# A change to a kernel

A Trainium2 kernel in raw Bass. Each change is traced through the code before it is run; then its result is given, and at the end why.

## The inputs

From the reference program:

~~~python
D_MODEL = 1024
BATCH = 1
SEQ = 512
DEPTH = 1
DEC_BATCH = 1
DEC_SEQ = 64
PAST_LEN = 512
CHUNK = 64
WINDOW = 128
WIN_CHUNKS = WINDOW // CHUNK
ATTN_HEADS = 8
ATTN_KV_HEADS = 2
ATTN_GROUP = ATTN_HEADS // ATTN_KV_HEADS
ATTN_HEAD_DIM = 64
RET_HEADS = 4
RET_KEY_DIM = 128
RET_VALUE_DIM = 256
RET_ROPE_BASE = 10000.0
FFN_HIDDEN = ((8 * D_MODEL + 3 * 256 - 1) // (3 * 256)) * 256
PLE_DIM = 256
NORM_EPS = 1e-6
GN_EPS = 1e-5
IN_SIZES = (ATTN_HEADS * ATTN_HEAD_DIM, ATTN_KV_HEADS * ATTN_HEAD_DIM, ATTN_KV_HEADS * ATTN_HEAD_DIM,
            RET_HEADS * RET_KEY_DIM, RET_HEADS * RET_KEY_DIM, RET_HEADS * RET_VALUE_DIM,
            RET_HEADS * RET_VALUE_DIM, D_MODEL, D_MODEL)
D_IN = sum(IN_SIZES)
kernel_name = 'swa_sink_retention_hybrid_stream_step'
_drawn_inputs = setup_inputs
def setup_inputs(seed: int = 0) -> dict:
    key = jax.random.key(seed)
    ks = jax.random.split(key, 24)
    f32 = jnp.float32
    n_win = min(WINDOW, PAST_LEN)
    def nrm(k, shape, scale):
        return jax.random.normal(k, shape, f32) * scale
    def gain(k):
        return 1.0 + nrm(k, (DEPTH, D_MODEL), 0.01)
    return {
        'x_prompt': nrm(ks[0], (BATCH, SEQ, D_MODEL), 1.0),
        'x_sample': nrm(ks[1], (DEC_BATCH, DEC_SEQ, D_MODEL), 1.0),
        'p_prompt': nrm(ks[2], (DEPTH, BATCH, SEQ, PLE_DIM), 1.0),
        'p_sample': nrm(ks[3], (DEPTH, DEC_BATCH, DEC_SEQ, PLE_DIM), 1.0),
        'cache_attn_k': nrm(ks[4], (DEPTH, DEC_BATCH, n_win, ATTN_KV_HEADS, ATTN_HEAD_DIM), 1.0),
        'cache_attn_v': nrm(ks[5], (DEPTH, DEC_BATCH, n_win, ATTN_KV_HEADS, ATTN_HEAD_DIM), 1.0),
        'state_ret': nrm(ks[6], (DEPTH, DEC_BATCH, RET_HEADS, RET_KEY_DIM, RET_VALUE_DIM), 0.5),
        'g_mix_pre': gain(ks[7]),
        'w_in': nrm(ks[8], (DEPTH, D_MODEL, D_IN), D_MODEL ** -0.5),
        'attn_sinks': nrm(ks[9], (DEPTH, ATTN_HEADS), 1.0),
        'w_branch_attn': nrm(ks[10], (DEPTH, ATTN_HEADS * ATTN_HEAD_DIM, D_MODEL), (ATTN_HEADS * ATTN_HEAD_DIM) ** -0.5),
        'w_branch_ret': nrm(ks[11], (DEPTH, RET_HEADS * RET_VALUE_DIM, D_MODEL), (RET_HEADS * RET_VALUE_DIM) ** -0.5),
        'w_out': nrm(ks[12], (DEPTH, D_MODEL, D_MODEL), D_MODEL ** -0.5),
        'g_mix_post': gain(ks[13]),
        'g_ffn_pre': gain(ks[14]),
        'w_ffn_gate': nrm(ks[15], (DEPTH, D_MODEL, FFN_HIDDEN), D_MODEL ** -0.5),
        'w_ffn_up': nrm(ks[16], (DEPTH, D_MODEL, FFN_HIDDEN), D_MODEL ** -0.5),
        'w_ffn_down': nrm(ks[17], (DEPTH, FFN_HIDDEN, D_MODEL), FFN_HIDDEN ** -0.5),
        'g_ffn_post': gain(ks[18]),
        'w_ple_proj': nrm(ks[19], (DEPTH, PLE_DIM, D_MODEL), PLE_DIM ** -0.5),
        'w_ple_gate': nrm(ks[20], (DEPTH, D_MODEL, D_MODEL), D_MODEL ** -0.5),
    }
def setup_inputs(seed=0):
    import zlib
    import numpy as np
    out = dict(_drawn_inputs(seed))
    spreads = {}
    factors = {'g_mix_pre': 3.462,
     'attn_sinks': 8.0,
     'g_mix_post': 6.909,
     'g_ffn_pre': 7.156,
     'g_ffn_post': 8.0}
    for name, (base, spread) in spreads.items():
        noise = np.random.default_rng([zlib.crc32(name.encode()), seed]).standard_normal(out[name].shape)
        drawn = base * np.exp(spread * noise) if base else spread * noise
        out[name] = __import__('jax').numpy.asarray(drawn.astype(out[name].dtype))
    for name, factor in factors.items():
        out[name] = (out[name] * factor).astype(out[name].dtype)
    return out
~~~

## The kernel

This version passes the check below. Parts that the changes do not touch are left out, as marked.

~~~python
from contextlib import ExitStack
import numpy as np
import concourse.bass as bass
from concourse import mybir
F32 = mybir.dt.float32
F32R = mybir.dt.float32r
ALU = mybir.AluOpType
ACT = mybir.ActivationFunctionType
P = 128
D = 1024
SEQ, DEC = 512, 64
ROWS = SEQ + DEC
# ... lines 13 to 15 left out
KD = D // P
HEADS, KV, HD = 8, 2, 64
GROUP = HEADS // KV
# ... lines 19 to 21 left out
FFN = 2816
FT = FFN // P
# ... lines 24 to 43 left out
U_OUT, J_OUT = U_MRG2 + 8, J_MRG2 + 8
# ... lines 45 to 114 left out
PLAIN = 3
QUART = KD // 2 * P
HT, HP = 3, HALF // 3
PRODUCTS = 7
# ... lines 119 to 121 left out
PA0, PS1, PS2, PA1, PS4, PS3, PB1 = range(PRODUCTS)
# ... lines 123 to 126 left out
def event_order():
# ... lines 128 to 135 left out
        order += [("prod", i, t) for i in tiles if i >= PLAIN for t in range(PRODUCTS)]
# ... lines 137 to 139 left out
    return order + split("gate", range(4)) + both("gate", range(4, KD))
def use_order():
    order = [("out", c) for c in range(KD)] + [("ffn", n) for n in range(2 * PLAIN)]
    for g, tiles in enumerate(GROUPS):
        order += [("prod", i, t) for i in tiles if i >= PLAIN for t in range(PRODUCTS)]
        order += [("down", KD * g + c) for c in range(KD)]
    return order + [("gate", c) for c in range(KD)]
EVENTS = event_order()
EVENT = {e: n + 1 for n, e in enumerate(EVENTS)}
def last_event(u):
    return EVENT[u] if u[0] == "prod" else EVENT[u + (1,)]
def weight_places():
    quarter, made, freed = {}, {}, {}
# ... lines 153 to 161 stand in the diff
        q += size
    return quarter, made, freed
QUARTER, MADE, FREED = weight_places()
def raw_places():
    place, count, freed = {}, {}, {}
    used = [U_OUT - 1, U_OUT, 0, 0]
# ... lines 168 to 174 stand in the diff
        place[u], count[u], freed[u] = s, 32 * loads[s], used[s]
        used[s] = MADE[("prod", u[1], PRODUCTS - 1)] if u[0] == "prod" else MADE[u]
        r += 1
    return place, count, freed
RAW, LOADS, RAW_FREED = raw_places()
def bank_turns():
# ... lines 181 to 183 left out
    for e in EVENTS:
        if e[0] == "prod":
# ... lines 186 to 207 left out
def encoder_layer(nc, x_p, x_s, p_p, p_s, cache_k, cache_v, state_in, g_mix_pre, w_in, sinks_in,
                  w_ba, w_br, w_out, g_mix_post, g_ffn_pre, w_fg, w_fu, w_fd, g_ffn_post, w_pp, w_pg,
                  table_in, scratch, y_p, y_s, k_p, v_p, r_p, k_s, v_s, r_s):
    with ExitStack() as ctx:
        base = (nc.sbuf_base + 63) // 64 * 64
        cursor = [base]
        def place(name, shape, dt=F32, at=None):
            size = int(np.prod(shape[1:])) * 4
            if at is None:
                at = cursor[0]
                cursor[0] += (size + 31) // 32 * 32
            assert at + size <= nc.sbuf_usable_end, (name, at + size, nc.sbuf_usable_end)
            return nc.alloc_sbuf_tensor_at(name, shape, dt, offset=at)
        def sem(name):
            return ctx.enter_context(nc.semaphore(name))
        tab = place("tab", [P, T_COLS])
        rot = place("rot", [P, 2, ROWS])
        ident = tab[:, T_ID:T_ID + P]
# ... lines 226 to 233 stand in the diff
        zt = place("zt", [P, 2, ROWS])
        ta = place("ta", [P, ROWS])
        tb = place("tb", [P, ROWS])
        ph_at = cursor[0]
# ... lines 238 to 260 left out
        cursor[0] = f_at
# ... lines 262 to 297 left out
        yh = place("yh", [P, KD, ROWS], F32R, at=c_at)
        ml = place("ml", [P, KD, ROWS], F32R, at=e_at)
        yl = place("yl", [P, KD, ROWS], F32R, at=d_at)
# ... lines 301 to 305 left out
        fl_at = fh_at + f_tiles * ROWS * 4
        fh = place("fh", [P, f_tiles, ROWS], F32R, at=fh_at)
        fl = place("fl", [P, f_tiles, ROWS], F32R, at=fl_at)
# ... lines 309 to 316 stand in the diff
        whi_p = place("whi_p", [P, KP, D], F32R)
        wlo_p = place("wlo_p", [P, KP, D], F32R)
        cursor[0] = fh_at
        yt = place("yt", [P, 2, HALF])
        y_row = place("y_row", [P, 4, HT, P])
# ... lines 322 to 327 stand in the diff
        cursor[0] = base + P * 4
        sqacc = place("sqacc", [P, ROWS])
        sq_out = place("sq_out", [P, 2, HALF])
        sq_at = cursor[0]
        sq_res = place("sq_res", [P, 3, HALF])
        assert cursor[0] <= base + (T_COLS + 2 * ROWS) * 4
        kept = place("kept", [P, 4, HALF], at=kept_at)
# ... lines 335 to 347 left out
        cache_in = sem("cache_in")
        loaded = [sem(f"loaded{s}") for s in range(4)]
# ... lines 350 to 355 stand in the diff
        init_done = sem("init_done")
        gain_t, gain_ready, sinks_ready = sem("gain_t"), sem("gain_ready"), sem("sinks_ready")
# ... lines 358 to 378 left out
        sq_ready, sq_added, sqr_ready, sqr_added = sem("sq_ready"), sem("sq_added"), sem("sqr_ready"), sem("sqr_added")
# ... lines 380 to 386 left out
        gate_ready, u3_ready, f_ready, f_hi, f_lo = (
            sem("gate_ready"), sem("u3_ready"), sem("f_ready"), sem("f_hi"), sem("f_lo"))
# ... lines 389 to 403 left out
        wpg_v = w_pg[0].rearrange("(k p) n -> p k n", p=P)
# ... lines 405 to 412 left out
        def raw_of(s):
            return raw[:, s, :] if s < 2 else raw2[:, s - 2, :]
        def hi_of(q):
# ... lines 416 to 421 stand in the diff
            return ap.rearrange("p (h n) -> p h n", h=2)
        block = ctx.enter_context(nc.Block())
        @block.sync
        def _(sp):
            def load(vs, parts):
                v, s = vs
                wait(sp, lo_ready, 2 * v + s - 1)
                assert len(parts) == 2
                for dst, src in parts:
                    sp.dma_start(dst, src).then_inc(loaded[s], 16)
# ... lines 432 to 444 left out
            def x_quarter(q):
# ... lines 446 to 448 left out
                sp.dma_start(x_row[0:DEC, RT - 1, cols], x_s[0][:, cols]).then_inc(x_in[q], 16)
# ... lines 450 to 473 left out
            def load_two(u, view, col, k0=0, ks=KD):
                s = RAW[u]
                if u in (("out", 2), ("out", 3)):
                    sp.wait_ge(unit_done, U_OUT)
                else:
                    sp.wait_ge(lo_ready, RAW_FREED[u])
                slot = raw_of(s).rearrange("p (k n) -> p k n", n=P)
                first = (ks + 1) // 2
                sp.dma_start(slot[:, 0:first, :], view[:, k0:k0 + first, col:col + P]).then_inc(loaded[s], 16)
                sp.dma_start(slot[:, first:ks, :], view[:, k0 + first:k0 + ks, col:col + P]).then_inc(loaded[s], 16)
            for c in range(4):
                load_two(("out", c), wo_v, P * c)
            sp.wait_ge(m_ready, KD)
            for k in range(KP):
                sp.dma_start(raw_p[:, k, :], wpp_v[:, k, :]).then_inc(ple_in, 16)
            for c in range(4, KD):
                load_two(("out", c), wo_v, P * c)
            for n in range(2 * PLAIN):
                load_two(("ffn", n), (wfg_v, wfu_v)[n % 2], P * (n // 2))
            for g, tiles in enumerate(GROUPS):
                for i in tiles:
                    if i >= PLAIN:
                        load_two(("prod", i, 0), wfg_v, P * i)
# ... lines 497 to 504 stand in the diff
                if h == 0:
                    sp.dma_start(y_p[0][0:HALF, at].rearrange("(i p) n -> p i n", p=HP), y_row[0:HP, q, :, :]
                                 ).then_inc(y_out[q], 16)
                else:
                    whole = HALF + 2 * HP
                    sp.dma_start(y_p[0][HALF:whole, at].rearrange("(i p) n -> p i n", p=HP), y_row[0:HP, q, 0:2, :]
                                 ).then_inc(y_out[q], 16)
                    sp.dma_start(y_p[0][whole:SEQ, at], y_row[0:SEQ - whole, q, 2, :]).then_inc(y_out[q], 16)
                    sp.dma_start(y_s[0][:, at], y_row[SEQ - whole:HP, q, 2, :]).then_inc(y_out[q], 16)
            for q in range(4):
                sp.wait_ge(y_out[q], Y_SENT[q])
        @block.tensor
        def _(pe):
# ... lines 518 to 527 left out
            def run_unit(vs, wa, rhs, ks=KD, k0=0, first=True, last=True, ready=None,
# ... lines 529 to 532 left out
                pe.wait_ge(lo_ready, 2 * v + s + 1)
# ... lines 534 to 549 left out
            def run_pair(units, jobs, rhs, ready, lag, before=None, tail=None):
                for step in range(KD + lag):
                    for n, k in ((0, step), (1, step - lag)):
# ... lines 553 to 559 left out
                        if k == 0:
                            wait(pe, acc_free[a], w)
                            pe.wait_ge(lo_ready, 2 * v + s + 1)
# ... lines 563 to 598 left out
            run_pair((unit(U_KV), unit(U_KV + 1)), (unit(J_KV), unit(J_KV + 1)), (xh, xl),
                     ready=lambda k: pe.wait_ge(xl_ready, k + 1), lag=3,
                     before=lambda k: x_transposes(k + 3) if 0 < k < KD - 3 else None, tail=first_factor)
# ... lines 602 to 731 left out
            seen = [0]
            def done(ins, e):
                seen[0] += 1
# ... lines 735 to 740 stand in the diff
                return hi[:, s % 2, at:at + P], lo[:, s % 2, at:at + P]
            def triple(e, weights, x_h, x_l, first, last):
                (w_h, w_l), bank = weights, bank_of(e)
# ... lines 744 to 746 left out
            def open_bank(e):
# ... lines 748 to 750 left out
                elif b == PB1:
# ... lines 752 to 757 left out
            def half_unit(kind, c, h, x_h, x_l, ks=KD, ready=None, hooks={}):
                e = (kind, c, h)
                pe.wait_ge(lo_ready, MADE[(kind, c)])
# ... lines 761 to 769 left out
            def several(kind, jobs, x_h, x_l, ks=KD, ready=None, hooks={}):
                for k in range(ks):
                    if ready is not None:
                        ready(k)
                    for c, h in jobs:
                        e = (kind, c, h)
                        if k == 0:
                            pe.wait_ge(lo_ready, MADE[(kind, c)])
                            open_bank(e)
                        ins = triple(e, weight((kind, c), k), x_h[:, k, cols(h)], x_l[:, k, cols(h)], k == 0, k == ks - 1)
                        if k == ks - 1:
                            done(ins, e)
                    if k in hooks:
                        hooks[k]()
            def half_sums_of(h, ready):
                pe.wait_ge(*ready)
                for i in range(HT):
                    at = h * HALF + i * HP
                    ins = nc.tensor.matmul(side[h][0:HP, HALF + i:HALF + i + 1], sqacc[:, at:at + HP], ones[:, 0:1],
                                           start=True, stop=True)
                ins.then_inc(half_sums[h], 1)
            def half_factor(h, n):
                pe.wait_ge(half_rstd[h], n + 1)
                for i in range(HT):
                    ins = nc.tensor.matmul(side[h][:, i * HP:(i + 1) * HP],
                                           rstd[0:HP, HT * h + i:HT * h + i + 1].to_broadcast([HP, P]),
                                           ident[0:HP, 0:HP], start=True, stop=True)
                ins.then_inc(half_bcast[h], 1)
            several("out", ((0, 0), (0, 1)), yh, ml, ready=lambda k: pe.wait_ge(m_lo, k + 1))
# ... lines 799 to 828 left out
            several("ffn", [(n, 0) for n in range(4)], yh, yl, ready=lambda k: pe.wait_ge(y_lo, k + 1))
            ple_units(range(PLE_FIRST, KD))
            several("ffn", ((0, 1), (1, 1)), yh, yl, ready=lambda k: pe.wait_ge(y_lo, KD + k + 1))
# ... lines 832 to 840 left out
            def product(i, t):
                e = ("prod", i, t)
                pe.wait_ge(lo_ready, MADE[e])
                if i == PLAIN and t in (PS1, PS2, PS3, PB1):
                    pe.wait_ge(t_lo, (PS1, PS2, PS3, PB1).index(t) + 1)
# ... lines 846 to 850 left out
            def f_wait(i):
                pe.wait_ge(f_lo, (3, 4, 6)[i] if i < PLAIN else PLAIN + i + 1)
            for g, tiles in enumerate(GROUPS):
# ... lines 854 to 858 left out
                several("down", ((c0, 0), (c0, 1)), fh, fl, ks, ready=lambda k: f_wait(tiles[k]))
                for c in range(c0 + 1, c0 + (KD if g < 2 else 4)):
                    for h in range(2):
                        half_unit("down", c, h, fh, fl, ks)
            for c in range(c0 + 4, c0 + KD):
                half_unit("down", c, 0, fh, fl, ks)
            half_unit("down", c0 + 4, 1, fh, fl, ks, hooks={4: lambda: half_sums_of(0, (sq_added, 24))})
            half_unit("down", c0 + 5, 1, fh, fl, ks, hooks={1: lambda: half_factor(0, 2)})
            half_unit("down", c0 + 6, 1, fh, fl, ks)
            half_unit("down", c0 + 7, 1, fh, fl, ks)
            def y_transposes(n):
                pe.wait_ge(y_ready, n + 1)
                wait(pe, y_rows, n - 1)
                for i in range(HT):
                    ins = nc.tensor.transpose(side[n % 2][0:HP, i * P:(i + 1) * P],
# ... lines 874 to 881 stand in the diff
                                                             5: lambda: y_transposes(3)})
            half_unit("gate", 4, 0, yh, yl, hooks={1: lambda: y_transposes(4), 4: lambda: y_transposes(5)})
            half_unit("gate", 4, 1, yh, yl, hooks={1: lambda: y_transposes(6), 3: lambda: y_transposes(7),
                                                   5: lambda: y_transposes(8)})
            for c in range(5, KD):
                for h in range(2):
                    half_unit("gate", c, h, yh, yl, hooks={4: lambda: y_transposes(2 * c + h - 1)})
# ... lines 889 to 891 left out
        def _(act):
            def split_hi(vs, n=KD * P):
                v, s = vs
                act.wait_ge(loaded[s], 32 * (v + 1))
                wait(act, unit_done, 2 * v + s - 1)
                nc.scalar.activation(whi[:, s, 0:n], raw[:, s, 0:n], ACT.Copy).then_inc(hi_ready, 1)
# ... lines 898 to 922 left out
            def row_factor(n):
                act.wait_ge(bcast_done, n + 1)
                nc.scalar.activation(rb[:, :], small[:, 0:ROWS], ACT.Copy).then_inc(rb_ready, 1)
# ... lines 926 to 928 left out
            for k in range(KP):
                act.wait_ge(xt_copied, KD + k + 1)
                nc.scalar.activation(ph[:, k, :], (ta, tb)[k][:, :], ACT.Copy).then_inc(ph_ready, 1)
# ... lines 932 to 934 left out
            nc.scalar.activation(va[0:DEC, RT, :], att[0:DEC, SEQ:SEQ + P], ACT.Copy).then_inc(va_rows, 1)
            nc.scalar.activation(k_row[:, 0, :], small[:, 1024:1152], ACT.Copy)
            nc.scalar.activation(k_row[0:DEC, 1, :], small[0:DEC, 1152:1280], ACT.Copy).then_inc(kv_rows, 1)
            split_hi(unit(U_HEAD))
            split_hi(unit(U_HEAD + 1))
            def att_piece(piece, g, b):
# ... lines 941 to 948 left out
                elif piece == "B":
                    if 0 in tiles:
                        act.wait_ge(att_t, n + 1)
                        nc.scalar.activation(prob_t[:, 0, 0:GROUP * nq], att[:, 0:GROUP * nq], ACT.Copy).then_inc(att_t0, 1)
                    else:
                        act.sem_inc(att_t0, 1)
                elif piece == "C":
# ... lines 956 to 958 left out
                    nc.scalar.activation(o_att[64 * g:64 * g + 64, :, span(P * b, nq)], src, ACT.Copy).then_inc(att_out, 1)
            def head_job(t, h):
                w, a = unit(J_HEAD + t, 6, h)
                if t in (0, 2):
# ... lines 963 to 967 left out
                    nc.scalar.activation(tb[64:128, :], zt[0:64, a, :], ACT.Copy).then_inc(swap_ready, 1)
# ... lines 969 to 1000 left out
            def gate(w, a, dst):
# ... lines 1002 to 1008 left out
            nc.scalar.activation(v_st[:, 0, :], cva[:, :], ACT.Copy).then_inc(cache_staged, 1)
            def branch_parts(tiles):
                for k in tiles:
                    dst, src = (ah[:, k, :], o_att[:, k, :]) if k < GROUP else \
                        (rh[:, k - GROUP, :], o_ret[:, k - GROUP, :])
                    nc.scalar.activation(dst, src, ACT.Copy).then_inc(branch_hi, 1)
# ... lines 1015 to 1036 left out
            def merged(c):
                act.wait_ge(m_ready, c + 1)
                settled()
                nc.scalar.activation(yh[:, span(c, 1), :].rearrange("p a n -> p (a n)"), ta[:, :], ACT.Copy).then_inc(m_hi, 1)
            with act.Fori(0, 4) as c:
                for n in range(4):
# ... lines 1043 to 1046 left out
                    if n >= 2:
                        w, a = unit(J_MRG + n, 4, c)
                        act.wait_ge(m_ready, c + 1)
                        gate(w, a, sig[:, span(c, 1), n - 2, :].rearrange("p a n -> p (a n)"))
            with act.Fori(0, 3) as c:
# ... lines 1052 to 1057 stand in the diff
                elif u in (("out", 2), ("out", 3)):
                    act.wait_ge(unit_done, U_OUT)
                elif FREED[u] > 0:
                    act.wait_ge(pe_done, FREED[u])
                q = QUARTER[u]
                dst = hi_of(q)
                if u[0] != "prod":
                    n = (down_tiles(u[1]) if u[0] == "down" else KD) * P
                    act.wait_ge(loaded[RAW[u]], LOADS[u])
                    nc.scalar.activation(dst[:, 0:n], raw_of(RAW[u])[:, 0:n], ACT.Copy).then_inc(hi_ready, 1)
                elif u[2] in (PA0, PA1, PB1):
                    part = ("prod", u[1], 1 if u[2] == PB1 else 0)
                    act.wait_ge(loaded[RAW[part]], LOADS[part])
                    at = 0 if u[2] == PA0 else QUART
                    nc.scalar.activation(dst[:, 0:QUART], raw_of(RAW[part])[:, at:at + QUART], ACT.Copy).then_inc(hi_ready, 1)
                else:
                    act.wait_ge(s_ready, 4 * (u[1] - PLAIN) + S_STEP[u[2]] + 1)
                    nc.scalar.activation(dst[:, 0:QUART], s_sum[:, S_STEP[u[2]], :], ACT.Copy).then_inc(hi_ready, 1)
# ... lines 1076 to 1080 left out
            def out_tile(c, h):
                e = ("out", c, h)
                act.wait_ge(pe_done, EVENT[e])
# ... lines 1084 to 1086 left out
                else:
                    n = SQUARES.index((c, h))
                    wait(act, sq_added, n - 1)
                    dst = sq_out[:, n % 2, :]
                nc.scalar.activation(dst, bank_of(e), ACT.Square).then_inc(bank_read[BANK[e]], 1)
            for c in range(4):
# ... lines 1093 to 1095 left out
                if c == 1:
                    act.wait_ge(ple_in, 32)
                    for k in range(KP):
                        nc.scalar.activation(whi_p[:, k, :], raw_p[:, k, :], ACT.Copy).then_inc(ple_hi, 1)
# ... lines 1100 to 1107 left out
            def y_high(k, h, src, n, ready):
                act.wait_ge(ready, n + 1)
                nc.scalar.activation(yh[:, k, cols(h)], src[:, k, cols(h)], ACT.Copy).then_inc(y_hi, 1)
            def ple_tile(c, h):
                e = ("ple", c, h)
                act.wait_ge(pe_done, EVENT[e])
                nc.scalar.activation(proj[:, c, cols(h)], bank_of(e), ACT.Copy).then_inc(bank_read[BANK[e]], 1)
# ... lines 1115 to 1144 left out
            def gate_silu(i, h):
                e = ("ffn", 2 * i, h)
                act.wait_ge(pe_done, EVENT[e])
                if i > 0:
                    before = ("ffn", 2 * i - 1, h)
                    act.wait_ge(bank_read[BANK[before]], TURN[before] + 1)
                nc.scalar.activation(tb[:, cols(h)], bank_of(e), ACT.Silu).then_inc(bank_read[BANK[e]], 1)
            def f_half(i, h):
                e = ("ffn", 2 * i + 1, h)
                act.wait_ge(bank_read[BANK[e]], TURN[e] + 1)
                nc.scalar.activation(fh[:, i, cols(h)], ta[:, cols(h)], ACT.Copy).then_inc(f_hi, 1)
            def t_high(t):
                act.wait_ge(t_ready, 4)
                nc.scalar.activation(th[:, t], t_full(t), ACT.Copy).then_inc(t_hi, 1)
# ... lines 1159 to 1186 left out
            def copy_out(e, dst):
                act.wait_ge(pe_done, EVENT[e])
                nc.scalar.activation(dst, bank_of(e), ACT.Copy).then_inc(bank_read[BANK[e]], 1)
            def f_high(i):
                act.wait_ge(f_ready, i - PLAIN + 1)
                nc.scalar.activation(fh[:, i - GROUPS[group_of(i)][0], :], ta[:, :], ACT.Copy).then_inc(f_hi, 1)
            def product_out(i, t, first, last):
# ... lines 1194 to 1202 left out
                if t == PS3:
                    for p in (PA1, PS4):
                        gate = ("prod", i, p)
                        act.wait_ge(bank_read[BANK[gate]], TURN[gate] + 1)
# ... lines 1207 to 1226 left out
            def down_square(c, h):
                e = ("down", 2 * KD + c, h)
# ... lines 1229 to 1231 left out
                else:
                    n = SQUARES.index((c, h))
                    act.wait_ge(sq_added, len(SQUARES) + max(n - 1, 0))
                    dst = sq_out[:, n % 2, :]
                nc.scalar.activation(dst, wd[:, c, cols(h)], ACT.Square).then_inc(sq_ready, 1)
            for c in range(4):
# ... lines 1238 to 1259 stand in the diff
                y_high(k, 1, res2, KD + k, res_done)
            def gate_out(n):
                e = Y_ORDER[n]
                act.wait_ge(pe_done, EVENT[e])
# ... lines 1264 to 1270 stand in the diff
                nc.scalar.activation(y_row[0:HP, n % 4, :, :].rearrange("p i n -> p (i n)"), side[n % 2][0:HP, 0:HT * P],
                                     ACT.Copy).then_inc(y_rows, 1)
            for n in range(4):
# ... lines 1274 to 1288 left out
        def _(dve):
            def settled():
                dve.sem_inc(dve_passed, 1)
            def split_lo(vs, n=KD * P):
                v, s = vs
                dve.wait_ge(hi_ready, 2 * v + s + 1)
                nc.vector.tensor_tensor(wlo[:, s, 0:n], raw[:, s, 0:n], whi[:, s, 0:n].bitcast(F32),
                                        ALU.subtract).then_inc(lo_ready, 1)
# ... lines 1297 to 1306 left out
            for k in range(KD + 1):
# ... lines 1308 to 1310 left out
                if k > 0:
                    dve.wait_ge(xt_copied, k)
                    dve.wait_ge(xh_ready, k)
                    nc.vector.scalar_tensor_tensor(xl[:, k - 1, :], x_t[:, k - 1, :], gains[:, k - 1:k],
                                                   xh[:, k - 1, :].bitcast(F32), ALU.mult, ALU.subtract).then_inc(xl_ready, 1)
# ... lines 1316 to 1344 left out
            for k in range(KP):
                dve.wait_ge(xt_copied, KD + k + 1)
                dve.wait_ge(ph_ready, k + 1)
                nc.vector.tensor_tensor(pl[:, k, :], (ta, tb)[k][:, :], ph[:, k, :].bitcast(F32),
                                        ALU.subtract).then_inc(pl_ready, 1)
# ... lines 1350 to 1400 left out
            def ret_piece(piece, c, r, slot):
# ... lines 1402 to 1426 left out
                elif piece == "N":
                    dve.wait_ge(ret_grstd, n + 1 + CREDIT)
                    dve.wait_ge(ret_C, n + 1 + CREDIT - earlier_use(c))
                    nc.vector.tensor_scalar(o_norm[:, c % 2, :], ret_o, moments[:, 0:1], grstd[:, 0:1],
                                            ALU.subtract, ALU.mult).then_inc(ret_norm, 1)
                elif piece == "C":
# ... lines 1433 to 1436 left out
                    gate = gr[:, span(slot, 1), :, at:at + size].rearrange("p a e n -> p (a e) n")
                    nc.vector.tensor_tensor(dst, src, gate, ALU.mult).then_inc(ret_gated, 1)
# ... lines 1439 to 1482 left out
            def branch_parts(tiles):
                for k in tiles:
                    dst, hi, src = (al[:, k, :], ah[:, k, :], o_att[:, k, :]) if k < GROUP else \
                        (rl[:, k - GROUP, :], rh[:, k - GROUP, :], o_ret[:, k - GROUP, :])
                    dve.wait_ge(branch_hi, k + 1)
                    nc.vector.tensor_tensor(dst, src, hi.bitcast(F32), ALU.subtract).then_inc(branch_lo, 1)
# ... lines 1489 to 1501 left out
            def gated(u, j, per, c, n, slot, col):
# ... lines 1503 to 1505 left out
                gate = sig[:, span(slot, 1), n, :].rearrange("p a (h n) -> p (a h) n", h=2)
                nc.vector.tensor_tensor(halves((tb, mb)[n][:, :]), acc_of(a), gate, ALU.mult).then_inc(acc_free[a], 1)
# ... lines 1508 to 1511 left out
            def merged_lo(c):
                dve.wait_ge(m_hi, c + 1)
                dst = ml[:, span(c, 1), :].rearrange("p a n -> p (a n)")
                hi = yh[:, span(c, 1), :].bitcast(F32).rearrange("p a n -> p (a n)")
                nc.vector.tensor_tensor(dst, ta[:, :], hi, ALU.subtract).then_inc(m_lo, 1)
# ... lines 1517 to 1539 left out
                w1, a1 = unit(J_MRG2 + 1, 2, c)
                merge_sum(c + 4, w1, a1)
                merged_lo(c + 4)
# ... lines 1543 to 1548 stand in the diff
                dst, high = lo_of(q), hi_of(q).bitcast(F32)
                if u[0] != "prod":
                    n = (down_tiles(u[1]) if u[0] == "down" else KD) * P
                    src = raw_of(RAW[u])
                else:
                    n = QUART
                    if u[2] in (PA0, PA1):
                        src = raw_of(RAW[("prod", u[1], 0)])[:, (0 if u[2] == PA0 else QUART):]
                    elif u[2] == PB1:
                        src = raw_of(RAW[("prod", u[1], 1)])[:, QUART:]
                    else:
                        src = s_sum[:, S_STEP[u[2]], :]
                nc.vector.tensor_tensor(dst[:, 0:n], src[:, 0:n], high[:, 0:n], ALU.subtract).then_inc(lo_ready, 1)
            for c in range(2, 4):
                lo(("out", c))
            def add_square(c, h):
# ... lines 1565 to 1567 left out
                wait(dve, sq_added, n)
                nc.vector.tensor_tensor(sqacc[:, cols(h)], sqacc[:, cols(h)], sq_out[:, n % 2, :], ALU.add).then_inc(sq_added, 1)
            for c in range(4):
# ... lines 1571 to 1573 left out
                if c == 2:
                    for k in range(KP):
                        dve.wait_ge(ple_hi, k + 1)
                        nc.vector.tensor_tensor(wlo_p[:, k, :], raw_p[:, k, :], whi_p[:, k, :].bitcast(F32),
                                                ALU.subtract).then_inc(ple_lo, 1)
# ... lines 1579 to 1601 left out
            def y_low(k, h, src, m):
                dve.wait_ge(y_hi, 2 * KD * m + KD * h + k + 1)
                nc.vector.tensor_tensor(yl[:, k, cols(h)], src[:, k, cols(h)], yh[:, k, cols(h)].bitcast(F32),
                                        ALU.subtract).then_inc(y_lo, 1)
# ... lines 1606 to 1652 left out
            def f_half(i, h, n):
                gate, up_ = ("ffn", 2 * i, h), ("ffn", 2 * i + 1, h)
                dve.wait_ge(bank_read[BANK[gate]], TURN[gate] + 1)
                dve.wait_ge(pe_done, EVENT[up_])
                wait(dve, f_lo, (0, 1, 0, 3, 2, 4)[n])
                nc.vector.tensor_tensor(ta[:, cols(h)], bank_of(up_), tb[:, cols(h)], ALU.mult).then_inc(bank_read[BANK[up_]], 1)
            def f_half_low(i, h, n):
                dve.wait_ge(f_hi, n + 1)
                nc.vector.tensor_tensor(fl[:, i, cols(h)], ta[:, cols(h)], fh[:, i, cols(h)].bitcast(F32),
                                        ALU.subtract).then_inc(f_lo, 1)
            def t_sum(t):
                lower, upper = slice(0, KD // 2), slice(KD // 2, KD)
                if t in (1, 3):
                    dve.wait_ge(t_ready, t)
                    nc.vector.scalar_tensor_tensor(t_full(t), t_full(t // 2), -1.0, wide[:, upper, cols((1 - t // 2) % 2)],
                                                   ALU.mult, ALU.subtract).then_inc(t_ready, 1)
# ... lines 1669 to 1698 left out
            def sum_of(i, t):
                a, b = (("prod", i, n) for n in range(2))
                for part in (a, b):
                    dve.wait_ge(loaded[RAW[part]], LOADS[part])
# ... lines 1703 to 1706 left out
                if t in (PS2, PS4):
                    dve.wait_ge(s_ready, 4 * (i - PLAIN) + S_STEP[t])
# ... lines 1709 to 1732 left out
            def f_low(i):
                dve.wait_ge(f_hi, PLAIN + i + 1)
                n = i - GROUPS[group_of(i)][0]
                nc.vector.tensor_tensor(fl[:, n, :], ta[:, :], fh[:, n, :].bitcast(F32), ALU.subtract).then_inc(f_lo, 1)
            def u_sums(i):
# ... lines 1738 to 1740 left out
                dve.wait_ge(pe_done, EVENT[p6])
# ... lines 1742 to 1744 left out
            def gate_sum(i):
                p5, p2, p3 = (("prod", i, t) for t in (PS1, PA1, PS4))
                dve.wait_ge(bank_read[BANK[p5]], TURN[p5] + 1)
                dve.wait_ge(pe_done, EVENT[p3])
                nc.vector.tensor_tensor(zt[:, 1, cols(0)], bank_of(p2), kept[:, 0, :], ALU.add).then_inc(bank_read[BANK[p2]], 1)
                nc.vector.tensor_tensor(zt[:, 1, cols(1)], bank_of(p3), kept[:, 1, :], ALU.add).then_inc(bank_read[BANK[p3]], 1)
            def up_late(i):
                p7 = ("prod", i, PS3)
                dve.wait_ge(pe_done, EVENT[p7])
                nc.vector.tensor_tensor(kept[:, 3, :], bank_of(p7), kept[:, 2, :], ALU.add).then_inc(u3_ready, 1)
                nc.vector.tensor_tensor(up[:, cols(1)], bank_of(p7), kept[:, 1, :], ALU.add).then_inc(bank_read[BANK[p7]], 1)
            def f_out(i):
                n = i - PLAIN
                p4, p7 = ("prod", i, PB1), ("prod", i, PS3)
                dve.wait_ge(pe_done, EVENT[p4])
# ... lines 1760 to 1763 left out
                dve.wait_ge(f_lo, PLAIN + i)
# ... lines 1765 to 1780 left out
            for g, tiles in enumerate(GROUPS):
# ... lines 1782 to 1787 left out
                if g < 2:
                    for c in range(KD):
                        for h in range(2):
                            e = ("down", c0 + c, h)
                            if g == 1:
                                dve.wait_ge(pe_done, EVENT[e])
# ... lines 1794 to 1799 left out
            def down_out(c, h):
                e = ("down", 2 * KD + c, h)
                dve.wait_ge(pe_done, EVENT[e])
                nc.vector.tensor_tensor(wd[:, c, cols(h)], bank_of(e), wd[:, c, cols(h)], ALU.add
                                        ).then_inc(bank_read[BANK[e]], 1)
            def add_down_square(c, h):
                n = SQUARES.index((c, h))
                dve.wait_ge(sq_ready, DOWN_SQUARE[(c, h)])
                dve.wait_ge(sq_added, len(SQUARES) + n)
                nc.vector.tensor_tensor(sqacc[:, cols(h)], sqacc[:, cols(h)], sq_out[:, n % 2, :], ALU.add).then_inc(sq_added, 1)
            for c in range(4):
                for h in range(2):
                    down_out(c, h)
# ... lines 1813 to 1821 stand in the diff
            dve.wait_ge(back_in, 32 * KD)
            for k in range(KD):
                scale(k, 0, wd, 2)
                if k > 0:
                    residual(k - 1, 0, wd, res2, 3 * KD, 1, res_done)
                if k > 1:
# ... lines 1828 to 1847 stand in the diff
                if k > 0:
                    residual(k - 1, 1, wd, res2, 3 * KD, 1, res_done)
                if k > 1:
# ... lines 1851 to 1854 left out
            for n, e in enumerate(Y_ORDER):
                _, c, h = e
                dve.wait_ge(bank_read[BANK[e]], TURN[e] + 1)
                wait(dve, y_t, n - 1)
                nc.vector.tensor_tensor(yt[:, n % 2, :], tb[:, cols(n % 2)], proj2[:, c, cols(h)], ALU.mult).then_inc(dve_y, 1)
# ... lines 1860 to 1866 stand in the diff
                pool.sem_inc(pool_passed, 1)
            for s_ in (ret_kst, ret_qd, ret_A, ret_sd, ret_kd, ret_B, ret_state, ret_grstd, ret_norm, ret_C,
# ... lines 1869 to 2018 left out
~~~

## The check

Each version is built for the chip and then run in the instruction-level simulator with its race detector on. The run must end, and the outputs must be finite and agree with the reference within bounds. A version can fail by a data race, a semaphore race, a deadlock, NaN or inf, wrong values, a read of memory that it has not written, or a refusal by the build. The simulator fills memory that was never written with NaN and refuses most reads of bytes that still belong to an earlier tile. The race detector takes semaphore waits and drains, with what follows from them, as order. Queue order serves between TensorE's matmuls and transposes, except in the row-tile case below; on another engine it does not order a compute instruction's write after an earlier compute instruction's read, whatever the distance. It also counts as data races, when nothing orders them, two engines on one PSUM bank and 32-partition quadrant, reads included; two matmuls from different row tiles of one tiling mode into one bank and quadrant; and two Pool instructions in which different Q7 cores both read or both write the same 16 partitions, the cores being counted from each operand's start partition. A wait on an engine's compute instruction covers its earlier compute instructions. Most reads of SBUF or PSUM bytes last written under another tensor's name are refused, padding included.

## Change 1, to the kernel above

~~~diff
--- before.py
+++ after.py
@@ -153,9 +153,15 @@
     reader = [0] * 8
     q = 0
     for n, u in enumerate(use_order()):
+        made[u] = U_OUT + n + 1
+        if u[0] == "gate":
+            if u[1] >= 4:
+                before = ("down", 2 * KD + u[1])
+                quarter[u], freed[u] = quarter[before], last_event(before)
+            continue
         size = 1 if u[0] == "prod" else 2
         q += q % size
-        quarter[u], made[u] = q % 8, U_OUT + n + 1
+        quarter[u] = q % 8
         freed[u] = max(reader[(q + i) % 8] for i in range(size))
         for i in range(size):
             reader[(q + i) % 8] = last_event(u)
@@ -168,7 +174,7 @@
     loads = [U_OUT // 2, U_OUT // 2, 0, 0]
     r = 0
     for u in use_order():
-        if u[0] == "prod" and u[2] > 1:
+        if u[0] == "prod" and u[2] > 1 or u[0] == "gate" and u[1] >= 4:
             continue
         s = r % 4
         loads[s] += 1
@@ -226,8 +232,10 @@
         gains = place("gains", [P, 4 * KD])
         ones = place("ones", [P, P])
         sinks = place("sinks", [P, HEADS])
+        raw_at = cursor[0]
         raw = place("raw", [P, 2, KD * P])
         whi = place("whi", [P, 2, KD * P], F32R)
+        wlo_at = cursor[0]
         wlo = place("wlo", [P, 2, KD * P], F32R)
         kept_at = cursor[0]
         rb = place("rb", [P, ROWS])
@@ -309,8 +317,10 @@
         t_low_part = place("t_low_part", [P, 2, KD // 2, HALF], at=fh_at + PLAIN * ROWS * 4)
         t_high_part = place("t_high_part", [P, 2, KD // 2, HALF], at=fl_at + PLAIN * ROWS * 4)
         cursor[0] = fl_at + f_tiles * ROWS * 4
+        raw2_at = cursor[0]
         raw2 = place("raw2", [P, 2, KD * P])
         whi2 = place("whi2", [P, 2, KD * P], F32R)
+        wlo2_at = cursor[0]
         wlo2 = place("wlo2", [P, 2, KD * P], F32R)
         cursor[0] = fh_at
         raw_p = place("raw_p", [P, KP, D])
@@ -322,6 +332,11 @@
         th = place("th", [P, 4, KD // 2, HALF], F32R, at=a_at)
         tl = place("tl", [P, 4, KD // 2, HALF], F32R, at=e_at)
         wd = place("wd", [P, KD, ROWS], at=b_at)
+        gate_hi = [place("gate_hi0", [P, 2, KD * P], F32R, at=ph_at), place("gate_hi1", [P, 2, KD * P], F32R, at=kept_at)]
+        raw_lo = place("raw_lo", [P, 2, KD * P], F32R, at=raw_at)
+        raw2_lo = place("raw2_lo", [P, 2, KD * P], F32R, at=raw2_at)
+        wlo_raw = place("wlo_raw", [P, 2, KD * P], at=wlo_at)
+        wlo2_raw = place("wlo2_raw", [P, 2, KD * P], at=wlo2_at)
         res2 = place("res2", [P, KD, ROWS], at=a_at)
         proj2 = place("proj2", [P, KD, ROWS], at=e_at)
         s_sum = place("s_sum", [P, 4, QUART], at=ph_at)
@@ -350,6 +365,7 @@
         hi_ready, lo_ready, unit_done = sem("hi_ready"), sem("lo_ready"), sem("unit_done")
         acc_free = [sem("acc_free0"), sem("acc_free1")]
         gate_sig = [sem("gate_sig0"), sem("gate_sig1")]
+        gate_in = [sem(f"gate_in{c}") for c in range(4)]
         ple_in, ple_hi, ple_lo = sem("ple_in"), sem("ple_hi"), sem("ple_lo")
         pe_done = sem("pe_done")
         bank_read = [sem(f"bank_read{b}") for b in range(PRODUCTS)]
@@ -416,6 +432,18 @@
             return (whi if q < 4 else whi2)[:, q // 2 % 2, q % 2 * QUART:]
         def lo_of(q):
             return (wlo if q < 4 else wlo2)[:, q // 2 % 2, q % 2 * QUART:]
+        def gate_raw(c):
+            if c < 4:
+                return raw_of(RAW[("gate", c)])
+            s = QUARTER[("gate", c)] // 2
+            return (wlo_raw if s < 2 else wlo2_raw)[:, s % 2, :]
+        def gate_high(c):
+            return gate_hi[c // 2][:, c % 2, :] if c < 4 else hi_of(QUARTER[("gate", c)])
+        def gate_low(c):
+            if c < 4:
+                s = RAW[("gate", c)]
+                return (raw_lo if s < 2 else raw2_lo)[:, s % 2, :]
+            return lo_of(QUARTER[("gate", c)])
         def t_full(t):
             return (t_low_part if t < 2 else t_high_part)[:, t % 2]
         def halves(ap):
@@ -497,8 +525,12 @@
                         load_two(("prod", i, 1), wfu_v, P * i)
                 for c in range(KD):
                     load_two(("down", KD * g + c), wfd_v, P * c, k0=tiles[0], ks=len(tiles))
-            for c in range(KD):
+            for c in range(4):
                 load_two(("gate", c), wpg_v, P * c)
+            for c in range(4, KD):
+                sp.wait_ge(pe_done, FREED[("gate", c)])
+                slot = gate_raw(c).rearrange("p (k n) -> p k n", n=P)
+                sp.dma_start(slot, wpg_v[:, :, P * c:P * (c + 1)]).then_inc(gate_in[c - 4], 16)
             for n, (_, c, h) in enumerate(Y_ORDER):
                 at, q = slice(c * P, (c + 1) * P), n % 4
                 sp.wait_ge(y_rows, n + 1)
@@ -735,6 +767,8 @@
                 assert EVENT[e] == seen[0], e
                 ins.then_inc(pe_done, 1)
             def weight(u, k):
+                if u[0] == "gate":
+                    return gate_high(u[1])[:, k * P:(k + 1) * P], gate_low(u[1])[:, k * P:(k + 1) * P]
                 q = QUARTER[u]
                 s, at = q // 2, q % 2 * QUART + k * P
                 hi, lo = (whi, wlo) if s < 2 else (whi2, wlo2)
@@ -874,8 +908,8 @@
                                               yt[:, n % 2, i * HP:(i + 1) * HP], ident)
                 ins.then_inc(y_t, 1)
             several("gate", ((0, 0), (1, 0)), yh, yl, ready=lambda k: pe.wait_ge(y_lo, 2 * KD + k + 1),
-                    hooks={2: lambda: half_sums_of(1, (sq_added, 28)), 4: lambda: half_factor(1, 2)})
-            several("gate", ((2, 0), (3, 0)), yh, yl)
+                    hooks={5: lambda: half_sums_of(1, (sq_added, 28))})
+            several("gate", ((2, 0), (3, 0)), yh, yl, hooks={0: lambda: half_factor(1, 2)})
             several("gate", ((0, 1), (1, 1)), yh, yl, ready=lambda k: pe.wait_ge(y_lo, 3 * KD + k + 1),
                     hooks={5: lambda: y_transposes(0)})
             several("gate", ((2, 1), (3, 1)), yh, yl, hooks={1: lambda: y_transposes(1), 3: lambda: y_transposes(2),
@@ -1052,6 +1086,16 @@
                 split_hi(unit(U_MRG2 + 2, 2, c), n=GROUP * P)
                 split_hi(unit(U_MRG2 + 3, 2, c))
                 merged(c + 4)
+            def gate_operand(c):
+                if c < 2:
+                    act.wait_ge(lo_ready, MADE[("prod", FT - 1, PB1)])
+                elif c < 4:
+                    act.wait_ge(f_lo, PLAIN + FT)
+                else:
+                    act.wait_ge(gate_in[c - 4], 16)
+                if c < 4:
+                    act.wait_ge(loaded[RAW[("gate", c)]], LOADS[("gate", c)])
+                nc.scalar.activation(gate_high(c), gate_raw(c), ACT.Copy).then_inc(hi_ready, 1)
             def hi(u):
                 if u in (("out", 0), ("out", 1)):
                     act.wait_ge(unit_done, U_OUT - 1 + u[1])
@@ -1238,22 +1282,21 @@
                 down_square(c, 0)
                 down_square(c, 1)
                 hi(("down", 2 * KD + c + 4))
+            gate_operand(0)
             for c in range(4, KD):
                 down_square(c, 0)
+                if c < 7:
+                    gate_operand(c - 3)
             down_square(4, 1)
-            hi(("gate", 0))
             y_high(0, 0, res2, 0, res_done)
             y_high(1, 0, res2, 1, res_done)
             down_square(5, 1)
-            hi(("gate", 1))
             y_high(2, 0, res2, 2, res_done)
             y_high(3, 0, res2, 3, res_done)
             down_square(6, 1)
-            hi(("gate", 2))
             y_high(4, 0, res2, 4, res_done)
             y_high(5, 0, res2, 5, res_done)
             down_square(7, 1)
-            hi(("gate", 3))
             y_high(6, 0, res2, 6, res_done)
             y_high(7, 0, res2, 7, res_done)
             for k in range(KD):
@@ -1264,7 +1307,7 @@
                 wait(act, y_ready, n - 1)
                 nc.scalar.activation(tb[:, cols(n % 2)], bank_of(e), ACT.Sigmoid).then_inc(bank_read[BANK[e]], 1)
                 if e[2] == 1 and e[1] < 4:
-                    hi(("gate", e[1] + 4))
+                    gate_operand(e[1] + 4)
             def y_rows_out(n):
                 act.wait_ge(y_t, n + 1)
                 wait(act, y_out[n % 4], Y_BEFORE[n])
@@ -1543,6 +1586,9 @@
             with dve.Fori(0, 3) as c:
                 merge_second(c, False)
             merge_second(3, True)
+            def gate_operand(c):
+                dve.wait_ge(hi_ready, MADE[("gate", c)])
+                nc.vector.tensor_tensor(gate_low(c), gate_raw(c), gate_high(c).bitcast(F32), ALU.subtract).then_inc(lo_ready, 1)
             def lo(u):
                 dve.wait_ge(hi_ready, MADE[u])
                 q = QUARTER[u]
@@ -1813,9 +1859,12 @@
                     if c > 0:
                         add_down_square(c, h)
                 lo(("down", 2 * KD + c + 4))
+            gate_operand(0)
             for c in range(4, KD):
                 down_out(c, 0)
                 add_down_square(c, 0)
+                if c < 7:
+                    gate_operand(c - 3)
             half_var_of(0, 2)
             down_out(4, 1)
             add_down_square(4, 1)
@@ -1828,20 +1877,16 @@
                     y_low(k - 2, 0, res2, 1)
                 if k == 1:
                     down_out(5, 1)
-                    lo(("gate", 0))
                 elif k == 3:
                     add_down_square(5, 1)
                     down_out(6, 1)
-                    lo(("gate", 1))
                 elif k == 6:
                     add_down_square(6, 1)
                     down_out(7, 1)
-                    lo(("gate", 2))
             residual(KD - 1, 0, wd, res2, 3 * KD, 1, res_done)
             y_low(KD - 2, 0, res2, 1)
             add_down_square(7, 1)
             y_low(KD - 1, 0, res2, 1)
-            lo(("gate", 3))
             half_var_of(1, 2)
             for k in range(KD):
                 scale(k, 1, wd, 2)
@@ -1860,7 +1905,7 @@
                 dve.wait_ge(dve_y, n + 1)
                 nc.vector.tensor_tensor(yt[:, n % 2, :], yt[:, n % 2, :], res2[:, c, cols(h)], ALU.add).then_inc(y_ready, 1)
                 if h == 1 and c < 4:
-                    lo(("gate", c + 4))
+                    gate_operand(c + 4)
         @block.gpsimd
         def _(pool):
             def settled():
~~~

### Trace

1. Hunks in order.
- `weight_places`: gates get only `made`. Gates 4 to 7 take the quarter of `("down", 16+c)`, with `freed` its last event.
- `raw_places`: gates 4 to 7 get no raw slot.
- New offsets are `raw_at`, `wlo_at`, `raw2_at`, `wlo2_at`. New tensors are `gate_hi0` (at `ph_at`), `gate_hi1` (at `kept_at`), `raw_lo`, `raw2_lo`, `wlo_raw`, `wlo2_raw`.
- Four semaphores `gate_in` and three helpers are added.
- SP: gates 0 to 3 use `load_two`; 4 to 7 use one DMA each into the wlo slots.
- PE: `weight` branches for gates. `half_sums_of(1)` moves to hook 5, and `half_factor(1, 2)` to hook 0 of the next `several`.
- ACT and DVE: `gate_operand` replaces `hi`/`lo` for gates, and 0 to 3 are made earlier.

2. Counters. `made[u] = U_OUT + n + 1` is set before the `continue`, so the numbering is unchanged. ACT issues `hi(("down",23))`, then `gate_operand` 0, 1, 2, 3 (c = 3 loop end, then c = 4, 5, 6 with `c - 3`), then 4 to 7 in `gate_out`. DVE issues the same sequence. Each adds one to `hi_ready` or `lo_ready`, so every `MADE` still names its own increment.

3. Quarters. The down units have size 2 and are consecutive, so downs 20 to 23 hold the four distinct whi/wlo slots. Gates 0 to 3 no longer occupy any. Does a later unit reuse a slot? None follows but gates 4 to 7, each in its own slot. `QUARTER` is not read for c < 4, because `weight`, `gate_high` and `gate_low` branch first. The rest of `half_unit` is left out.

4. Raw slots. Successive raw users step `r % 4`, so gate c (0 to 3) follows down 20+c. `RAW_FREED` is that down's `MADE`, waited on `lo_ready`; `lo` has read raw by then and had waited for `hi`. DVE runs `lo(down 20)` to `lo(down 23)` before `gate_operand(0)`, so the loads can arrive. Two DMAs of 16 give 32 per load, matching `LOADS`.

5. `raw_lo`. DVE writes `gate_low(c)` over `gate_raw(c)`: the same slot s, 1024 elements, element on element. It is one `tensor_tensor`, which on fp32 runs at 1x according to the Trainium skill on VectorE perf modes, so no second port runs ahead. ACT's read of raw is closed by `dve.wait_ge(hi_ready, MADE[("gate", c)])`. PE then reads under `raw_lo`, the last writer's name. No later load targets the four slots.

6. `gate_hi0`. Bytes: 2·1024·4 = 8192. `s_sum` is 4·512·4 = 8192 at the same `ph_at`, an exact cover. Who still reads `s_sum` when ACT writes? The product index order ends with PB1, and `act.wait_ge(lo_ready, MADE[("prod", FT - 1, PB1)])` comes after every `lo` of the sums, each of which waited for its `hi`. No live `s_sum` bytes remain.

7. `gate_hi1`. From `kept_at`: rb 0 to 2304, zt to 6912, ta to 9216, tb to 11520, then `ph_at`. The 8192 bytes cover rb, all of zt and the first 1280 bytes of ta. tb, later the sigmoid's target, is untouched. Is ta still being read? `f_lo` counts 6 halves for the plain tiles plus 19 for tiles 3 to 21, which is 25, and `PLAIN + FT` = 25. The last increment is `f_low(21)`, reading ta after `f_hi`, so ACT's read is covered too. `gate_sum`, `up_late` and `f_out` of tile 21 feed that value.

8. Could something use rb, zt or ta after that? The printed end phase writes the factor to `side[h]`, uses `sqacc`, `sq_out`, `wd`, `res2`, `yh`, `yl`, `tb[:, cols(n % 2)]` and `yt`. No printed ACT or DVE line there copies a factor to rb. The bodies of `scale` and `residual` are left out; this stays a risk, though no printed line shows a fault.

9. Gates 4 to 7. SP waits `pe_done >= FREED` = the event of `(down, 16+c, 1)`, issued after h = 0 of that unit. Both PE readings of the slot's whi and wlo are then over. The DMA writes `wlo_raw` or `wlo2_raw`, the same base and shape as wlo. ACT waits `gate_in[c-4] >= 16`, the full count for one DMA and a semaphore of its own. ACT reads `wlo_raw` and writes whi, whose PE reads are ordered through SP and the DMA. DVE waits `hi_ready`, reads `wlo_raw` and `whi`, and writes `wlo` in place. PE waits `MADE` and reads wlo under the wlo name. The order is complete.

10. Shapes. `slot` is [P, 1024] viewed as p k n, 8 by 128; `wpg_v[:, :, P*c:P*(c+1)]` is [P, 8, 128] in fp32. The copy is fp32 to fp32, so SP may issue it. The F32R operands of matmul are written by ACT Copy and the DVE subtract, as `hi` and `lo` wrote theirs. Each alias lies on existing space, so no total grows.

11. SP order. Could the new `pe_done` waits block something? After them SP only sends y rows. PE reaches `(down, 23, 1)` without SP: its weights were loaded earlier. The issuer of the `back_in` transfers is left out, but no printed SP line after the gate loads issues them.

12. ACT against DVE at c = 4. ACT: `down_square(4,0)`, then `gate_operand(1)`. DVE: `down_out(4,0)`, `add_down_square(4,0)`, `gate_operand(1)`. The square waits for earlier `sq_added`; DVE's operand waits only for ACT's copy, which follows that square. At c = 6 the order is the same with gate 3, and c = 7 makes none. No cycle.

13. Moved PE hooks. Hook 5 waits `sq_added >= 28`. DVE's `add_down_square(7, 1)` stands after `y_low(6, 0)` and before `y_low(7, 0)`, none needing a gate result. `half_var_of(1, 2)` follows `y_low(7, 0)`, and `half_factor(1, 2)` waits for what follows it. Before that hook PE opens the banks of gates (2,0) and (3,0). Their previous down tiles are drained by `down_out(7,1)` at k = 6 at the latest. Would gate (2,0) share a bank with (0,0)? ACT reads that one only after `y_high(k, 1)`, which would be a cycle. `bank_turns` is left out; seven banks leave room for four open gates, and nothing printed shows a clash.

14. Removed waits. `hi(("gate", 0))` gave ACT a `pe_done` wait before `y_high(0, 0)`. Is yh still protected? `res_done` follows DVE's half-0 scaling by the factor that PE produces in the hook of `(down, 21, 1)`, after all earlier readers of yh. DVE's removed `lo` calls waited only on `hi_ready`; `y_low` keeps its `y_hi` wait.

15. PE on gate 4 waits for `gate_operand(4)`, made in the Y iteration of (0,1). DVE there waits `y_t` n − 1 = 3 for n = 4, and PE transposes 0 to 2 before `several` (2,1),(3,1) ends. It progresses.

16. Weighing. No certain fault appears. The riskiest new access is ACT's write of `gate_hi1` over rb, zt and ta, closed by `act.wait_ge(f_lo, PLAIN + FT)`. What remains is the unseen `scale`, `residual` and `bank_turns`. The forecast is that this version passes.

Verdict before the run: it passes the check (chance of passing: 82 in 100).

### Result

The version passed the check. It also gave the right result on a Trainium2 chip.

## Why change 1 passed

A near version failed with a semaphore race:

~~~text
SemaphoreRace: Activation (I-9071) waits for semaphore $121 gate_in >= 16, which can be met by SP (I-680) (incremented it to 16) and also by SP (I-686) (incremented it to 64): on hardware the wait may pass after either.
~~~

From that version to this one:

~~~diff
--- before.py
+++ after.py
@@ -366,5 +366,5 @@
         acc_free = [sem("acc_free0"), sem("acc_free1")]
         gate_sig = [sem("gate_sig0"), sem("gate_sig1")]
-        gate_in = sem("gate_in")
+        gate_in = [sem(f"gate_in{c}") for c in range(4)]
         ple_in, ple_hi, ple_lo = sem("ple_in"), sem("ple_hi"), sem("ple_lo")
         pe_done = sem("pe_done")
@@ -531,5 +531,5 @@
                 sp.wait_ge(pe_done, FREED[("gate", c)])
                 slot = gate_raw(c).rearrange("p (k n) -> p k n", n=P)
-                sp.dma_start(slot, wpg_v[:, :, P * c:P * (c + 1)]).then_inc(gate_in, 16)
+                sp.dma_start(slot, wpg_v[:, :, P * c:P * (c + 1)]).then_inc(gate_in[c - 4], 16)
             for n, (_, c, h) in enumerate(Y_ORDER):
                 at, q = slice(c * P, (c + 1) * P), n % 4
@@ -1093,5 +1093,5 @@
                     act.wait_ge(f_lo, PLAIN + FT)
                 else:
-                    act.wait_ge(gate_in, 16 * (c - 3))
+                    act.wait_ge(gate_in[c - 4], 16)
                 if c < 4:
                     act.wait_ge(loaded[RAW[("gate", c)]], LOADS[("gate", c)])
~~~

The easiest place to break is the loading of gates 4 to 7. SP issues four DMAs, each after only `sp.wait_ge(pe_done, FREED[("gate", c)])`. Those waits order the slot reuse on PE. They do not make one gate DMA land before the next is issued. All four down units have finished on PE before ACT reaches `gate_operand(4)`, so all four loads may be in flight.

`gate_in = [sem(f"gate_in{c}") for c in range(4)]` keeps it right. Each semaphore gets one increment of 16, from the DMA that fills that slot, and ACT's `act.wait_ge(gate_in[c - 4], 16)` asks for exactly that. DVE then follows ACT through `hi_ready`, and PE follows DVE through `lo_ready`.

The near version had one `gate_in`, raised to 16, 32, 48 and 64, with waits `16 * (c - 3)`. The message shows the wait for 16, likely gate 4's, being met by I-680 or by I-686, likely the first and last of the four loads.

The rule that the wait may pass after either increment comes from the message. The Trainium skill, "DMA: Bandwidth & Descriptors", gives the mechanism: a DMA's engines finish independently, so another DMA's partial completions can fill the count while the first slot is still stale. It asks for one semaphore per in-flight slot.

The trace in hindsight. The forecast was right. Step 9 decided it: "the full count for one DMA and a semaphore of its own" is what the near version lacked, though the step did not say why one shared count would fail. The counts recompute: 6 + 19 = 25 for `f_lo`, and 2304 + 4608 + 1280 = 8192 bytes for `gate_hi1`. Steps 8, 13 and 15 rested in part on left-out lines: the bodies of `scale` and `residual`, `bank_turns` (where "seven banks leave room" was a guess), and `Y_ORDER`. The simulator pass settles these for the checker: no race on rb, zt or ta, no bank clash and no deadlock in the late gate order. The chip run separately gave the right result.

To carry over. When a change adds several DMAs that may be in flight together, check that each increment of a semaphore that a consumer's wait does not count is ordered after that wait or after the increments it counts; a semaphore raised by the consumer's own DMA alone ensures this. Waits on PE progress before each issue do not by themselves order the DMAs' completions.
